# A change to a kernel

A Trainium2 kernel in Tile. Each change is traced through the code before it is run; then its result is given, and at the end why.

## The inputs

From the reference program:

~~~python
D_MODEL = 2048
BATCH = 1
SEQ = 256
DEPTH = 1
N_MIXERS = 2
GRID_W = 64
N_HEADS = 16
HEAD_DIM = D_MODEL // N_HEADS
WIN_H_MAX = 8
WIN_W = 16
CONV_WIDTH = 31
D_FF = 4 * D_MODEL
N_CONV_LAYERS = (DEPTH + N_MIXERS - 1) // N_MIXERS
N_NA_LAYERS = DEPTH // N_MIXERS
NORM_EPS = 1e-5
CHUNK = 64
HEAD_DIM_2 = 128
N_HEADS_SB = 8
N_HEADS_FOX = 8
W_SB = N_HEADS_SB * HEAD_DIM_2
W_FOX = N_HEADS_FOX * HEAD_DIM_2
MIX_WIDTH = W_SB + W_FOX
IN_COLS = 3 * W_SB + 3 * W_FOX + N_HEADS_FOX
D_FF_2 = 4 * D_MODEL
Q_BLOCK = 128
EPS = 1e-6
_drawn_inputs = setup_inputs
def setup_inputs(seed=0):
    out = dict(first_inputs(seed))
    for name, value in second_inputs(seed + 1).items():
        if name != "x":
            out[name + "_2"] = value
    return out
def setup_inputs(seed=0):
    import zlib
    import numpy as np
    out = dict(_drawn_inputs(seed))
    spreads = {}
    factors = {'norm_mix_g': 3.879,
     'norm_ffn_g': 2.925,
     'conv_b_pw1': 3.34,
     'conv_ln_g': 3.372,
     'conv_ln_b': 3.562,
     'conv_b_dw': 5.631,
     'conv_b_pw2': 5.415}
    for name, (base, spread) in spreads.items():
        noise = np.random.default_rng([zlib.crc32(name.encode()), seed]).standard_normal(out[name].shape)
        drawn = base * np.exp(spread * noise) if base else spread * noise
        out[name] = __import__('jax').numpy.asarray(drawn.astype(out[name].dtype))
    for name, factor in factors.items():
        out[name] = (out[name] * factor).astype(out[name].dtype)
    return out
~~~

## The kernel

This version passes the check below.

~~~python
from contextlib import ExitStack
import concourse.bass as bass
import concourse.tile as tile
from concourse import mybir
from concourse._compat import with_exitstack
from concourse.masks import make_identity
F32 = mybir.dt.float32
F32R = mybir.dt.float32r
AF = mybir.ActivationFunctionType
ALU = mybir.AluOpType
AX = mybir.AxisListType
PSUM = bass.MemoryType.PSUM
P = 128
T = 256
D = 2048
FF = 8192
KT = 31
PAD = 15
NB = 16
HD = 128
EPS1 = 1e-5
EPS2 = 1e-6
NEG = -3.0e38
N_PE = 4
N_PE_LAST = (10, 15)
LOADS = 3
SPLITS = 2
@with_exitstack
def kernel_body(
    ctx, tc, x, norm_mix_g, norm_ffn_g, final_norm_g, w_pw1, b_pw1, w_dw, b_dw,
    ln_g, ln_b, w_pw2, b_pw2, ffn_up, ffn_down, g_attn, w_in, b_f, g_out_sb,
    g_out_fox, w_out, g_mlp, w_up2, w_down2, g_final, out,
):
    nc = tc.nc
    x, out = x[0], out[0]
    norm_mix_g, norm_ffn_g, g_attn, g_mlp = (a[0] for a in (norm_mix_g, norm_ffn_g, g_attn, g_mlp))
    w_pw1, b_pw1, w_dw, b_dw, ln_g, ln_b, w_pw2, b_pw2 = (
        a[0] for a in (w_pw1, b_pw1, w_dw, b_dw, ln_g, ln_b, w_pw2, b_pw2))
    ffn_up, ffn_down, w_in, w_out, w_up2, w_down2 = (
        a[0] for a in (ffn_up, ffn_down, w_in, w_out, w_up2, w_down2))
    g_out_sb, g_out_fox = g_out_sb[0], g_out_fox[0]
    const = ctx.enter_context(tc.tile_pool(name="const", bufs=1))
    wpool = ctx.enter_context(tc.tile_pool(name="wpool", bufs=3))
    xpool = ctx.enter_context(tc.tile_pool(name="xpool", bufs=7))
    work = ctx.enter_context(tc.tile_pool(name="work", bufs=6))
    small = ctx.enter_context(tc.tile_pool(name="small", bufs=2))
    psum = ctx.enter_context(tc.tile_pool(name="psum", bufs=2, space=PSUM))
    def ps2(shape, name):
        return psum.tile(shape, F32, tag="ps2", name=name, bufs=2)
    def ps1(shape, name):
        return psum.tile(shape, F32, tag="ps1", name=name, bufs=4)
    def wk(shape, name):
        return work.tile(shape, F32, tag="wk", name=name)
    def xt_tile(name):
        return xpool.tile([P, 4, 2, T], F32R, tag="xt", name=name)
    state = {}
    ident = const.tile([P, P], F32, name="ident")
    ones = const.tile([P, P], F32, name="ones")
    ones_c = const.tile([P, P], F32, name="ones_c")
    fmask = const.tile([P, 3, P], F32, name="fmask")
    smask = const.tile([P, 3, P], F32, name="smask")
    tri = const.tile([P, P], F32, name="tri")
    col = const.tile([P, 4], F32, name="col")
    vt = const.tile([P, 176], F32, name="vt")
    wd = const.tile([P, NB, 32], F32, name="wd")
    bf16c = const.tile([16, 1], F32, name="bf16c")
    gcomb = const.tile([P, NB], F32, name="gcomb")
    res = const.tile([P, 2, D], F32, name="res")
    one_c, eps1_c, eps2_c, zero_c = (col[:, i:i + 1] for i in range(4))
    G_MIX, G_FFN, G_ATTN, G_MLP, G_FIN, B_DW, LN_G, LN_B = (16 * i for i in range(8))
    B_PW1, G_SB, G_FOX = 128, 160, 168
    def vcol(base, i):
        return vt[:, base + i:base + i + 1]
    def bcast_rows(v, name):
        t = xpool.tile([P, D], F32, tag="xt", name=name)
        nc.scalar.dma_start(out=t, in_=bass.AP(tensor=v.tensor, offset=v.offset, ap=[[0, P], [1, D]]))
        return t
    steps = []
    def unit_std(w, r0, c0):
        return ([(4, 512, 0, w[r0:r0 + 512, c0:c0 + 512])], "v")
    raws, parts = {}, {}
    def load(i):
        srcs, lo = steps[i][0]
        raw = wpool.tile([P, D], F32, tag="raw", name=f"raw{i}")
        for k, width, off, ap in srcs:
            dst = raw.rearrange("p (k c) -> p k c", k=k)
            n = ap.shape[1]
            nc.sync.dma_start(out=dst[:, :, off:off + n], in_=ap.rearrange("(k p) c -> p k c", p=P))
        raws[i] = raw
    def split(i):
        srcs, eng = steps[i][0]
        raw = raws.pop(i)
        hi = wpool.tile([P, D], F32R, tag="hi", name=f"hi{i}")
        lo = wpool.tile([P, D], F32R, tag="lo", name=f"lo{i}")
        nc.scalar.copy(hi, raw)
        e = nc.gpsimd if eng == "p" else nc.vector
        e.tensor_tensor(out=lo, in0=raw, in1=hi.bitcast(F32), op=ALU.subtract)
        k = srcs[0][0]
        parts[i] = (hi.rearrange("p (k c) -> p k c", k=k), lo.rearrange("p (k c) -> p k c", k=k))
    pending = []
    def defer(n, fn):
        pending.append([n, fn])
    def step(unit, fn):
        steps.append((unit, fn))
    def run_pending():
        for e in pending:
            e[0] -= 1
        while True:
            for j, e in enumerate(pending):
                if e[0] <= 0:
                    pending.pop(j)
                    e[1]()
                    break
            else:
                return
    def emit_all():
        nl = ns = 0
        for i, (unit, fn) in enumerate(steps):
            while nl < min(len(steps), i + LOADS + SPLITS):
                load(nl)
                nl += 1
                if ns < nl - LOADS:
                    split(ns)
                    ns += 1
            while ns < min(len(steps), i + SPLITS + 1):
                split(ns)
                ns += 1
            hi, lo = parts.pop(i)
            fn(hi, lo)
            run_pending()
        while pending:
            run_pending()
    mm = nc.tensor.matmul
    def split_act(src, hi, lo):
        nc.scalar.copy(hi, src)
        nc.vector.tensor_tensor(out=lo, in0=src, in1=hi.bitcast(F32), op=ALU.subtract)
    def transpose_chunk(src, h, c, gain, dst):
        pt = ps1([P, 4, P], f"pt{h}{c}")
        for k in range(4):
            nc.tensor.transpose(pt[:, k, :], src[:, k * P:(k + 1) * P], ident)
        xf = wk([P, 4, P], "xf")
        g = gain[:, 4 * c:4 * c + 4].unsqueeze(2).to_broadcast([P, 4, P])
        nc.vector.tensor_tensor(out=xf, in0=pt, in1=g, op=ALU.mult)
        split_act(xf, dst[:, :, 0, h * P:(h + 1) * P], dst[:, :, 1, h * P:(h + 1) * P])
    def newton(r, a, t):
        nc.vector.tensor_tensor(out=t, in0=r, in1=r, op=ALU.mult)
        nc.vector.tensor_tensor(out=t, in0=t, in1=a, op=ALU.mult)
        nc.vector.tensor_scalar(out=t, in0=t, scalar1=-0.5, scalar2=1.5, op0=ALU.mult, op1=ALU.add)
        nc.vector.tensor_tensor(out=r, in0=r, in1=t, op=ALU.mult)
    def rstd_of(ss, eps, name):
        a = small.tile([P, 2], F32, tag="rs_a", name="rs_a")
        t = small.tile([P, 2], F32, tag="rs_t", name="rs_t")
        r = small.tile([P, 2], F32, tag=name, name=name)
        nc.vector.tensor_reduce(out=a, in_=ss, axis=AX.X, op=ALU.add)
        nc.vector.tensor_scalar(out=a, in0=a, scalar1=1.0 / D, scalar2=eps, op0=ALU.mult, op1=ALU.add)
        nc.scalar.activation(out=t, in_=a, func=AF.Ln)
        nc.scalar.activation(out=r, in_=t, func=AF.Exp, scale=-0.5)
        newton(r, a, t)
        return r
    def sumsq(ss, h, c):
        junk = wk([P, 512], "junk")
        nc.scalar.activation(out=junk, in_=res[:, h, c * 512:(c + 1) * 512], func=AF.Square,
                             accum_out=ss[:, h, c:c + 1])
    def new_ss(name):
        return small.tile([P, 2, 4], F32, tag="ss", name=name, bufs=2)
    def ws_unit(ps, hi, lo, xt, kq, m0=0, nm=4):
        for m in range(nm):
            for k in range(4):
                wh, wl = hi[:, k, m * P:(m + 1) * P], lo[:, k, m * P:(m + 1) * P]
                o = ps[m]
                last = kq == 3 and k == 3
                if last:
                    mm(o[:, 0:T], wl, xt[:, k, 0, :], start=False, stop=False, skip_group_check=True)
                mm(o, wh, xt[:, k, :, :], start=(kq == 0 and k == 0), stop=last)
                if not last:
                    mm(o[:, 0:T], wl, xt[:, k, 0, :], start=False, stop=False, skip_group_check=True)
    def xs_unit(ps, hi, lo, xt, first, last):
        for h in range(2):
            tok = slice(h * P, (h + 1) * P)
            for k in range(4):
                xh, xl = xt[:, k, 0, tok], xt[:, k, 1, tok]
                mm(ps[h], xh, hi[:, k, :], start=(first and k == 0), stop=False)
                mm(ps[h], xh, lo[:, k, :], start=False, stop=False)
                mm(ps[h], xl, hi[:, k, :], start=False, stop=(last and k == 3))
    s1 = ExitStack()
    p1 = s1.enter_context(tc.tile_pool(name="stage1", bufs=1))
    def prologue():
        for h in range(2):
            for j in range(2):
                nc.sync.dma_start(out=res[:, h, j * 1024:(j + 1) * 1024],
                                  in_=x[h * P:(h + 1) * P, j * 1024:(j + 1) * 1024])
        make_identity(nc, ident)
        nc.vector.memset(col[:, 0:1], 1.0)
        nc.vector.memset(col[:, 1:2], EPS1)
        nc.vector.memset(col[:, 2:3], EPS2)
        nc.vector.memset(col[:, 3:4], 0.0)
        nc.vector.memset(ones, 1.0)
        va = wk([P, P], "va")
        vb = wk([P, P], "vb")
        for i, g in enumerate((norm_mix_g, norm_ffn_g, g_attn, g_mlp, final_norm_g, b_dw, ln_g, ln_b)):
            nc.scalar.dma_start(out=va[16 * i:16 * i + 16, :], in_=g.rearrange("(k p) -> k p", p=P))
        nc.scalar.dma_start(out=vb[0:32, :], in_=b_pw1.rearrange("(k p) -> k p", p=P))
        nc.scalar.dma_start(out=vb[32:40, :], in_=g_out_sb.rearrange("(k p) -> k p", p=P))
        nc.scalar.dma_start(out=vb[40:48, :], in_=g_out_fox.rearrange("(k p) -> k p", p=P))
        wdr = wpool.tile([P, D], F32, tag="raw", name="wdr")[0:KT, :]
        nc.scalar.dma_start(out=wdr, in_=w_dw)
        rowbc = bcast_rows(b_pw2, "bpw2")
        for j in range(2):
            nc.scalar.dma_start(out=bf16c[8 * j:8 * j + 8, :], in_=b_f.rearrange("o p -> p o"))
        ss0 = new_ss("ss0")
        for h in range(2):
            for c in range(4):
                sumsq(ss0, h, c)
        r = rstd_of(ss0, EPS1, "r0")
        pv = ps1([P, 512], "pv")
        nc.tensor.transpose(pv[:, 0:P], va, ident)
        nc.tensor.transpose(pv[:, P:176], vb[:48, :], ident[:48, :48])
        nc.scalar.copy(vt, pv[:, :176])
        xts = []
        for c in range(4):
            xt = xt_tile(f"xa{c}")
            xts.append(xt)
            for h in range(2):
                xn = wk([P, 512], "xn")
                src = res[:, h, c * 512:(c + 1) * 512]
                if h == 0:
                    nc.scalar.activation(out=xn, in_=src, func=AF.Copy, scale=r[:, h:h + 1])
                else:
                    nc.vector.tensor_scalar(out=xn, in0=src, scalar1=r[:, h:h + 1], scalar2=None, op0=ALU.mult)
                transpose_chunk(xn, h, c, vt[:, G_MIX:G_MIX + 16], xt)
        state["xa"] = xts
        pw = ps1([P, NB, 32], "pw")
        for cb in range(NB):
            nc.tensor.transpose(pw[:, cb, 0:KT], wdr[:, cb * P:(cb + 1) * P], ident[:KT, :KT])
        nc.vector.tensor_copy(wd[:, :, 0:KT], pw[:, :, 0:KT])
        for h in range(2):
            nc.gpsimd.tensor_tensor(out=res[:, h, :], in0=res[:, h, :], in1=rowbc, op=ALU.add)
        nc.gpsimd.memset(ones_c, 1.0 / 1024)
        nc.gpsimd.memset(fmask, 0.0)
        nc.gpsimd.memset(smask, 1.0)
        nc.gpsimd.memset(tri, -1.0)
        for b in (0, 2):
            nc.gpsimd.affine_select(out=fmask[:, b, :], in_=fmask[:, b, :], pattern=[[-1, P]],
                                    compare_op=ALU.is_ge, fill=NEG, base=0, channel_multiplier=1)
            nc.gpsimd.affine_select(out=smask[:, b, :], in_=smask[:, b, :], pattern=[[1, P]],
                                    compare_op=ALU.is_ge, fill=0.0, base=-1, channel_multiplier=-1)
        nc.gpsimd.affine_select(out=tri, in_=tri, pattern=[[-1, P]], compare_op=ALU.is_ge,
                                fill=0.0, base=0, channel_multiplier=1)
    xs_t = p1.tile([P, NB, T], F32, name="xs_t")
    u_t = [p1.tile([P, 2, T + 2 * PAD], F32, name=f"u{i}") for i in range(3)]
    acc0 = p1.tile([P, T], F32, name="acc0")
    acc1 = p1.tile([P, T], F32, name="acc1")
    acc2 = p1.tile([P, T], F32, name="acc2")
    s_bc = p1.tile([P, T], F32, name="s_bc")
    delta = p1.tile([P, T], F32, name="delta")
    lnr = p1.tile([P, T], F32, name="lnr")
    groups = [(2 * i, 2 * i + 1) for i in range(7)] + [(14,), (15,)]
    def glu(gi, ps):
        cbs = groups[gi]
        u = u_t[gi % 3]
        for i, cb in enumerate(cbs):
            sg = wk([P, T], "sg")
            nc.scalar.activation(out=sg, in_=ps[:, 2 + i, :], func=AF.Sigmoid, bias=vcol(B_PW1, 16 + cb))
            nc.vector.scalar_tensor_tensor(out=u[:, i, PAD:PAD + T], in0=ps[:, i, :], scalar=vcol(B_PW1, cb),
                                           in1=sg, op0=ALU.add, op1=ALU.mult)
    def diags(gi):
        cbs = groups[gi]
        n = N_PE if len(cbs) == 2 else N_PE_LAST[gi - 7]
        dg = []
        for i, cb in enumerate(cbs):
            for j in range(n):
                if len(dg) % 8 == 0:
                    t = p1.tile([P, 8, P], F32, tag="dg", name=f"dg{gi}", bufs=3)
                d = t[:, len(dg) % 8, :]
                nc.scalar.activation(out=d, in_=ident, func=AF.Copy, scale=wd[:, cb, j:j + 1])
                dg.append(d)
        return dg
    def stats(xs, last=False):
        sq = wk([P, T], "sq")
        nc.scalar.activation(out=sq, in_=xs, func=AF.Square)
        if not last:
            nc.gpsimd.tensor_tensor(out=acc1, in0=acc1, in1=xs, op=ALU.add)
            nc.gpsimd.tensor_tensor(out=acc2, in0=acc2, in1=sq, op=ALU.add)
        return sq
    def conv(gi):
        cbs = groups[gi]
        u = u_t[gi % 3]
        dg = state.pop(("dg", gi))
        ca = ps1([P, 2, T], f"ca{gi}")
        if len(cbs) == 2:
            n = N_PE
            for i in range(2):
                for j in range(n):
                    mm(ca[:, i, :], dg[i * n + j], u[:, i, j:j + T], start=(j == 0), stop=(j == n - 1))
            for j in range(n, KT):
                for i, cb in enumerate(cbs):
                    nc.vector.scalar_tensor_tensor(out=ca[:, i, :], in0=u[:, i, j:j + T],
                                                   scalar=wd[:, cb, j:j + 1], in1=ca[:, i, :],
                                                   op0=ALU.mult, op1=ALU.add)
            for i, cb in enumerate(cbs):
                v = xs_t[:, cb, :]
                if cb < 8:
                    nc.scalar.activation(out=v, in_=ca[:, i, :], func=AF.Identity, bias=vcol(B_DW, cb))
                    nc.gpsimd.tensor_tensor(out=acc0, in0=acc0, in1=v, op=ALU.add)
                else:
                    nc.vector.scalar_tensor_tensor(out=v, in0=ca[:, i, :], scalar=vcol(B_DW, cb), in1=s_bc,
                                                   op0=ALU.add, op1=ALU.subtract)
                    stats(v)
            if gi == 3:
                sp = ps1([P, T], "sp")
                mm(sp, ones_c, acc0, start=True, stop=True)
                nc.scalar.copy(s_bc, sp)
                nc.gpsimd.memset(ones_c, 1.0 / D)
                for cb in range(8):
                    nc.gpsimd.tensor_tensor(out=xs_t[:, cb, :], in0=xs_t[:, cb, :], in1=s_bc, op=ALU.subtract)
                    stats(xs_t[:, cb, :])
        else:
            cb = cbs[0]
            n = N_PE_LAST[gi - 7]
            for j in range(n):
                mm(ca[:, 0, :], dg[j], u[:, 0, j:j + T], start=(j == 0), stop=(j == n - 1))
            a = [wk([P, T], f"cv{i}") for i in range(2)]
            for j in range(n, KT):
                i = (j - n) % 2
                w = wd[:, cb, j:j + 1]
                src = u[:, 0, j:j + T]
                if j == n:
                    nc.vector.tensor_scalar(out=a[0], in0=src, scalar1=w, scalar2=vcol(B_DW, cb),
                                            op0=ALU.mult, op1=ALU.add)
                else:
                    nc.vector.scalar_tensor_tensor(out=a[i], in0=src, scalar=w, in1=s_bc if j == n + 1 else a[i],
                                                   op0=ALU.mult, op1=ALU.subtract if j == n + 1 else ALU.add)
            nc.vector.tensor_tensor(out=a[0], in0=a[0], in1=a[1], op=ALU.add)
            nc.vector.tensor_tensor(out=xs_t[:, cb, :], in0=ca[:, 0, :], in1=a[0], op=ALU.add)
            state["sq", cb] = stats(xs_t[:, cb, :], last=True)
    def layer_norm():
        e = ps1([P, 2, T], "lne")
        for i, rows in enumerate(((acc1, xs_t[:, 14, :], xs_t[:, 15, :]),
                                  (acc2, state.pop(("sq", 14)), state.pop(("sq", 15))))):
            for j, rr in enumerate(rows):
                mm(e[:, i, :], ones_c, rr, start=(j == 0), stop=(j == 2))
        nc.scalar.copy(delta, e[:, 0, :])
        a, t = wk([P, T], "ln_a"), wk([P, T], "ln_t")
        nc.vector.tensor_tensor(out=t, in0=delta, in1=delta, op=ALU.mult)
        nc.vector.scalar_tensor_tensor(out=a, in0=e[:, 1, :], scalar=EPS1, in1=t, op0=ALU.add, op1=ALU.subtract)
        nc.scalar.activation(out=t, in_=a, func=AF.Ln)
        nc.scalar.activation(out=lnr, in_=t, func=AF.Exp, scale=-0.5)
        newton(lnr, a, t)
        ys = [xt_tile(f"y{q}") for q in range(4)]
        for cb in range(NB):
            t = wk([P, T], "ln_x")
            nc.vector.tensor_tensor(out=t, in0=xs_t[:, cb, :], in1=delta, op=ALU.subtract)
            nc.vector.tensor_tensor(out=t, in0=t, in1=lnr, op=ALU.mult)
            y = wk([P, T], "ln_y")
            nc.scalar.activation(out=y, in_=t, func=AF.Silu, bias=vcol(LN_B, cb), scale=vcol(LN_G, cb))
            split_act(y, ys[cb // 4][:, cb % 4, 0, :], ys[cb // 4][:, cb % 4, 1, :])
        state["y"] = ys
    def stage1_group(gi):
        cbs = groups[gi]
        if len(cbs) == 2:
            for kq in range(4):
                c0 = cbs[0] * P
                unit = ([(4, 512, 0, w_pw1[kq * 512:(kq + 1) * 512, c0:c0 + 256]),
                         (4, 512, 256, w_pw1[kq * 512:(kq + 1) * 512, D + c0:D + c0 + 256])], "p")
                def fn(hi, lo, kq=kq):
                    if kq == 0:
                        state["pw1"] = ps2([P, 4, T], f"pw1_{gi}")
                        state["dg", gi] = diags(gi)
                    ps, xt = state["pw1"], state["xa"][kq]
                    for m in range(4):
                        for k in range(4):
                            wh, wl = hi[:, k, m * P:(m + 1) * P], lo[:, k, m * P:(m + 1) * P]
                            first = kq == 0 and k == 0
                            last = kq == 3 and k == 3
                            mm(ps[:, m, :], wh, xt[:, k, 0, :], start=first and m % 2 == 0, stop=False,
                               skip_group_check=True)
                            mm(ps[:, m, :], wh, xt[:, k, 1, :], start=False, stop=False, skip_group_check=True)
                            mm(ps[:, m, :], wl, xt[:, k, 0, :], start=False, stop=last, skip_group_check=True)
                    if kq == 3:
                        glu(gi, ps)
                        defer(2, lambda: conv(gi))
                step(unit, fn)
        else:
            for kq in range(2):
                c0 = cbs[0] * P
                unit = ([(8, 256, 0, w_pw1[kq * 1024:(kq + 1) * 1024, c0:c0 + P]),
                         (8, 256, P, w_pw1[kq * 1024:(kq + 1) * 1024, D + c0:D + c0 + P])], "p")
                def fn(hi, lo, kq=kq):
                    if kq == 0:
                        state["pw1"] = ps2([P, 4, T], f"pw1_{gi}")
                        state["dg", gi] = diags(gi)
                    ps = state["pw1"]
                    for m in range(2):
                        for k in range(8):
                            xt = state["xa"][(kq * 8 + k) // 4]
                            wh, wl = hi[:, k, m * P:(m + 1) * P], lo[:, k, m * P:(m + 1) * P]
                            o = ps[:, 2 * m, :]
                            mm(o, wh, xt[:, k % 4, 0, :], start=(kq == 0 and k == 0), stop=False)
                            mm(o, wh, xt[:, k % 4, 1, :], start=False, stop=False)
                            mm(o, wl, xt[:, k % 4, 0, :], start=False, stop=(kq == 1 and k == 7))
                    if kq == 1:
                        glu(gi, ps)
                        if gi == 7:
                            defer(1, lambda: conv(gi))
                        else:
                            conv(gi)
                            layer_norm()
                step(unit, fn)
    def post_chunk(c, ss, gain, xts, delay):
        for h in range(2):
            sumsq(ss, h, c)
        def tr():
            xt = xt_tile("xn")
            for h in range(2):
                transpose_chunk(res[:, h, c * 512:(c + 1) * 512], h, c, gain, xt)
            xts.append(xt)
            if len(xts) == 4 and "after" in state:
                state.pop("after")()
        defer(delay, tr)
    def pw2():
        def evac(ps, c):
            for h in range(2):
                r = res[:, h, c * 512:(c + 1) * 512]
                nc.vector.tensor_tensor(out=r, in0=ps[h], in1=r, op=ALU.add)
            if c == 0:
                state["ss"] = new_ss("ss1")
                state["xt"] = []
            post_chunk(c, state["ss"], vt[:, G_FFN:G_FFN + 16], state["xt"], 1)
            if c == 3:
                r = rstd_of(state["ss"], EPS1, "r1")
                r2 = small.tile([P, 2], F32, tag="rsq", name="rsq1")
                nc.vector.tensor_tensor(out=r2, in0=r, in1=r, op=ALU.mult)
                state["rsq"] = r2
                s1.close()
        order = [(q, c) for q in range(4) for c in (0, 1)] + [(q, c) for c in (2, 3) for q in range(4)]
        for q, c in order:
            def fn(hi, lo, q=q, c=c):
                if q == 0:
                    if c < 2:
                        state["pp", c] = [ps1([P, 512], f"pp{c}{h}") for h in range(2)]
                    else:
                        t = ps2([P, 2, 512], f"pp{c}")
                        state["pp", c] = [t[:, h, :] for h in range(2)]
                ps = state["pp", c]
                xs_unit(ps, hi, lo, state["y"][q], q == 0, q == 3)
                if q == 3:
                    evac(ps, c)
            step(unit_std(w_pw2, q * 512, c * 512), fn)
    def ffn(w_u, w_d, tail):
        NG = FF // 512
        def up(g):
            for kq in range(4):
                def fn(hi, lo, kq=kq):
                    if kq == 0:
                        state["up"] = [ps2([P, 2, 512], f"up{i}") for i in range(2)]
                    pss = state["up"]
                    ws_unit([pss[m // 2][:, m % 2, :] for m in range(4)], hi, lo, state["xt"][kq], kq)
                    if kq == 3:
                        act = xt_tile("act")
                        for i in range(2):
                            ps = pss[i]
                            t = wk([P, 2, T], "u_t")
                            nc.scalar.copy(t, ps[:, :, T:2 * T])
                            z = wk([P, 2, T], "u_z")
                            nc.vector.tensor_tensor(out=z, in0=ps[:, :, 0:T], in1=t, op=ALU.add)
                            nc.vector.scalar_tensor_tensor(out=z, in0=z, scalar=0.0, in1=z, op0=ALU.max, op1=ALU.mult)
                            split_act(z, act[:, 2 * i:2 * i + 2, 0, :], act[:, 2 * i:2 * i + 2, 1, :])
                        state["act", g] = act
                step(unit_std(w_u, kq * 512, g * 512), fn)
        def down(g):
            for c in range(4):
                def fn(hi, lo, c=c):
                    ps = [ps1([P, 512], f"dn{h}") for h in range(2)]
                    xs_unit(ps, hi, lo, state["act", g], True, True)
                    for h in range(2):
                        r = res[:, h, c * 512:(c + 1) * 512]
                        nc.vector.scalar_tensor_tensor(out=r, in0=ps[h], scalar=state["rsq"][:, h:h + 1], in1=r,
                                                       op0=ALU.mult, op1=ALU.add)
                    if g == NG - 1:
                        tail(c)
                    if c == 3:
                        state.pop(("act", g))
                step(unit_std(w_d, g * 512, c * 512), fn)
        up(0)
        for g in range(NG):
            if g + 1 < NG:
                up(g + 1)
            down(g)
    def ffn1_tail(c):
        if c == 0:
            state["ss"] = new_ss("ss2")
            state["xt"] = []
            nc.vector.tensor_tensor(out=gcomb, in0=vt[:, G_FIN:G_FIN + 16], in1=vt[:, G_ATTN:G_ATTN + 16], op=ALU.mult)
            state["row"] = bcast_rows(final_norm_g, "gfin1")
        post_chunk(c, state["ss"], gcomb, state["xt"], 1)
        if c == 3:
            state["r1"] = rstd_of(state["ss"], EPS1, "r1")
            state["after"] = second_norm
    def second_norm():
        r1, rowbc = state["r1"], state.pop("row")
        ss = new_ss("ss3")
        for c in range(4):
            for h in range(2):
                r = res[:, h, c * 512:(c + 1) * 512]
                nc.vector.scalar_tensor_tensor(out=r, in0=r, scalar=r1[:, h:h + 1], in1=rowbc[:, c * 512:(c + 1) * 512],
                                               op0=ALU.mult, op1=ALU.mult)
                sumsq(ss, h, c)
        r2 = rstd_of(ss, EPS2, "r2")
        rt = small.tile([P, 2], F32, tag="rt", name="rt")
        nc.vector.tensor_tensor(out=rt, in0=r1, in1=r2, op=ALU.mult)
        state["rt"] = rt
        pr = ps1([P, T], "pr")
        for h in range(2):
            dgr = wk([P, P], "dgr")
            nc.vector.tensor_scalar(out=dgr, in0=ident, scalar1=rt[:, h:h + 1], scalar2=None, op0=ALU.mult)
            mm(pr[:, h * P:(h + 1) * P], ones, dgr, start=True, stop=True)
        rb = state["ap"].tile([P, 2, T], F32, name="rb")
        nc.scalar.copy(rb[:, 0, :], pr)
        nc.scalar.activation(out=rb[:, 1, :], in_=pr, func=AF.Copy, scale=float(HD) ** -0.5)
        state["rb"] = rb
    s2 = ExitStack()
    def open_attention():
        ap = s2.enter_context(tc.tile_pool(name="attn", bufs=1))
        state["ap"] = ap
        wf = ap.tile([P, NB, 8], F32, name="wf")
        nc.scalar.dma_start(out=wf, in_=w_in[:, 6144:6152].rearrange("(k p) c -> p k c", p=P))
        state["wf"] = wf
    def forget_gate():
        ap, wf = state["ap"], state["wf"]
        pf = ps1([P, T], "pf")
        for kb in range(NB):
            rep = ap.tile([P, 16, 8], F32, tag="wfr", name="wfr", bufs=2)
            nc.vector.tensor_copy(rep, wf[:, kb, :].unsqueeze(1).to_broadcast([P, 16, 8]))
            wh = ap.tile([P, P], F32R, tag="wfh", name="wfh", bufs=2)
            wl = ap.tile([P, P], F32R, tag="wfl", name="wfl", bufs=2)
            split_act(rep.rearrange("p a b -> p (a b)"), wh, wl)
            xt = state["xt"][kb // 4]
            k = kb % 4
            mm(pf, wh, xt[:, k, 0, :], start=(kb == 0), stop=False)
            mm(pf, wh, xt[:, k, 1, :], start=False, stop=False)
            mm(pf, wl, xt[:, k, 0, :], start=False, stop=(kb == NB - 1))
        f = wk([16, T], "f_a")
        a = wk([16, T], "f_b")
        c16 = ap.tile([16, T], F32, name="c16")
        nc.vector.tensor_tensor(out=f, in0=pf[0:16, :], in1=state["rb"][0:16, 0, :], op=ALU.mult)
        nc.vector.tensor_scalar(out=f, in0=f, scalar1=bf16c, scalar2=None, op0=ALU.add)
        nc.scalar.activation(out=a, in_=f, func=AF.Abs)
        nc.scalar.activation(out=a, in_=a, func=AF.Exp, scale=-1.0)
        nc.scalar.activation(out=a, in_=a, func=AF.Ln, bias=one_c[0:16, :])
        nc.vector.scalar_tensor_tensor(out=f, in0=f, scalar=0.0, in1=a, op0=ALU.min, op1=ALU.subtract)
        nc.vector.memset(a, 1.0)
        nc.vector.tensor_tensor_scan(out=c16, data0=a, data1=f, initial=0.0, op0=ALU.mult, op1=ALU.add)
        state["c16"] = c16
    def attention(kind, grp, qk, v, mt):
        ap = state["ap"]
        qT, kT = qk
        out_steps = []
        for pair in range(2):
            st = {}
            heads = (2 * pair, 2 * pair + 1)
            def z_step(heads=heads, st=st):
                for h in heads:
                    z = ps1([P, 3, P], f"z{h}")
                    if kind == "fox":
                        hh = 4 * grp + h
                        lr = [wk([16, T], t) for t in ("lf", "rf")]
                        nc.vector.tensor_scalar(out=lr[0], in0=state["c16"], scalar1=ident[0:16, hh:hh + 1],
                                                scalar2=ident[0:16, 8 + hh:9 + hh], op0=ALU.mult, op1=ALU.subtract)
                        nc.vector.tensor_scalar(out=lr[1], in0=state["c16"], scalar1=ident[0:16, 8 + hh:9 + hh],
                                                scalar2=ident[0:16, hh:hh + 1], op0=ALU.mult, op1=ALU.add)
                        mm(z[:, 0, :], qT[:, h, 0:P], kT[:, h, 0:P], start=True, stop=False)
                        mm(z[:, 0, :], lr[0][:, 0:P], lr[1][:, 0:P], start=False, stop=True)
                        o = z[:, 1:3, :]
                        mm(o, qT[:, h, P:T], kT[:, h, :], start=True, stop=False)
                        mm(o, lr[0][:, P:T], lr[1], start=False, stop=True)
                        zm = ap.tile([P, 3, P], F32, tag="at", name="zm", bufs=6)
                        nc.vector.tensor_tensor(out=zm, in0=z, in1=fmask, op=ALU.add)
                        mx = small.tile([P, 2], F32, tag="mx", name="mx")
                        nc.vector.tensor_reduce(out=mx[:, 0:1], in_=zm[:, 0, :], axis=AX.X, op=ALU.max)
                        nc.vector.tensor_reduce(out=mx[:, 1:2], in_=zm[:, 1:3, :], axis=AX.XY, op=ALU.max)
                        nc.vector.tensor_scalar(out=mx, in0=mx, scalar1=-1.0, scalar2=None, op0=ALU.mult)
                        sm = small.tile([P, 2], F32, tag="sm", name="sm")
                        pe = ap.tile([P, 3, P], F32, tag="at", name="pe", bufs=6)
                        nc.scalar.activation(out=pe[:, 0, :], in_=zm[:, 0, :], func=AF.Exp, bias=mx[:, 0:1],
                                             accum_out=sm[:, 0:1])
                        nc.scalar.activation(out=pe[:, 1:3, :], in_=zm[:, 1:3, :], func=AF.Exp, bias=mx[:, 1:2],
                                             accum_out=sm[:, 1:2])
                        nc.vector.reciprocal(out=sm, in_=sm)
                        nc.vector.tensor_scalar(out=pe[:, 0, :], in0=pe[:, 0, :], scalar1=sm[:, 0:1], scalar2=None,
                                                op0=ALU.mult)
                        nc.vector.tensor_scalar(out=pe[:, 1:3, :], in0=pe[:, 1:3, :], scalar1=sm[:, 1:2], scalar2=None,
                                                op0=ALU.mult)
                        st["p", h] = pe
                    else:
                        mm(z[:, 0:2, :], kT[:, h, 0:P], qT[:, h, :], start=True, stop=True, skip_group_check=True)
                        mm(z[:, 2, :], kT[:, h, P:T], qT[:, h, P:T], start=False, stop=True, skip_group_check=True)
                        e = ap.tile([P, 3, P], F32, tag="at", name="e", bufs=6)
                        nc.scalar.activation(out=e, in_=z, func=AF.Abs)
                        nc.scalar.activation(out=e, in_=e, func=AF.Exp, scale=-1.0)
                        nc.scalar.activation(out=e, in_=e, func=AF.Ln, bias=one_c)
                        nc.vector.scalar_tensor_tensor(out=e, in0=z, scalar=0.0, in1=e, op0=ALU.max, op1=ALU.add)
                        nc.vector.tensor_tensor(out=e, in0=e, in1=smask, op=ALU.mult)
                        st["e", h] = e
                        st["z", h] = z
            def mid_step(heads=heads, st=st):
                for h in heads:
                    if kind == "fox":
                        pe = st["p", h]
                        pt = ps1([P, 3, P], "pT")
                        for b in range(3):
                            nc.tensor.transpose(pt[:, b, :], pe[:, b, :], ident)
                        a = ap.tile([P, 3, P], F32, tag="at", name="pTs", bufs=6)
                        nc.scalar.copy(a, pt)
                    else:
                        z, e = st["z", h], st["e", h]
                        mm(z[:, 0:2, :], tri, e[:, 0:2, :], start=False, stop=True, skip_group_check=True)
                        mm(z[:, 2, :], tri, e[:, 2, :], start=False, stop=True, skip_group_check=True)
                        mm(z[:, 1, :], state["negones"], e[:, 2, :], start=False, stop=True, skip_group_check=True)
                        a = ap.tile([P, 3, P], F32, tag="at", name="a", bufs=6)
                        nc.scalar.activation(out=a, in_=z, func=AF.Exp)
                        nc.vector.tensor_tensor(out=a, in0=a, in1=smask, op=ALU.mult)
                    st["a", h] = a
            def av_step(heads=heads, st=st):
                o = ps1([P, 2, T], "o")
                for i, h in enumerate(heads):
                    a = st["a", h]
                    if kind == "fox":
                        b01, b2 = a[:, 0:2, :], a[:, 2, :]
                    else:
                        b01, b2 = a[:, 0:2, :], a[:, 2, :]
                    mm(o[:, i, :], v[:, 0, h * HD:(h + 1) * HD], b01, start=(i == 0), stop=True, skip_group_check=True)
                    mm(o[:, i, P:T], v[:, 1, h * HD:(h + 1) * HD], b2, start=False, stop=True, skip_group_check=True)
                sq = wk([P, 2, T], "osq")
                nc.scalar.activation(out=sq, in_=o, func=AF.Square)
                st["o"], st["sq"] = o, sq
            def norm_step(heads=heads, st=st):
                o, sq = st["o"], st["sq"]
                m = ps1([P, 2, T], "om")
                mm(m, state["ones_h"], sq, start=True, stop=True)
                l, r, t = wk([P, 2, T], "hl"), wk([P, 2, T], "hr"), wk([P, 2, T], "ht")
                nc.scalar.activation(out=l, in_=m, func=AF.Ln, bias=eps2_c)
                nc.scalar.activation(out=r, in_=l, func=AF.Exp, scale=-0.5)
                nc.vector.tensor_tensor(out=t, in0=r, in1=r, op=ALU.mult)
                nc.vector.scalar_tensor_tensor(out=t, in0=m, scalar=EPS2, in1=t, op0=ALU.add, op1=ALU.mult)
                nc.vector.tensor_scalar(out=t, in0=t, scalar1=-0.5, scalar2=1.5, op0=ALU.mult, op1=ALU.add)
                nc.vector.tensor_tensor(out=r, in0=r, in1=t, op=ALU.mult)
                for i, h in enumerate(heads):
                    g = vcol(G_FOX if kind == "fox" else G_SB, 4 * grp + h)
                    nc.vector.scalar_tensor_tensor(out=l[:, i, :], in0=o[:, i, :], scalar=g, in1=r[:, i, :],
                                                   op0=ALU.mult, op1=ALU.mult)
                split_act(l, mt[:, heads[0]:heads[0] + 2, 0, :], mt[:, heads[0]:heads[0] + 2, 1, :])
            out_steps += [z_step, mid_step, av_step, norm_step]
        return out_steps
    GROUPS = (("fox", 0), ("fox", 1), ("sb", 0), ("sb", 1))
    def mixer():
        def proj(kind, grp, gi):
            base = 0 if kind == "sb" else 3072
            for which in (0, 1):
                for kq in range(4):
                    def fn(hi, lo, kq=kq, which=which):
                        ap = state["ap"]
                        if kq == 0:
                            state["pj"] = [ps2([P, 2, 512], f"pj{i}") for i in range(2)]
                        pss = state["pj"]
                        ws_unit([pss[m // 2][:, m % 2, :] for m in range(4)], hi, lo, state["xt"][kq], kq)
                        if kq == 3:
                            dst = ap.tile([P, 4, T], F32, tag="qk", name=f"qk{which}", bufs=4)
                            rb = state["rb"][:, 1 - which:2 - which, :].to_broadcast([P, 2, T])
                            for i in range(2):
                                t = wk([P, 2, T], "q_t")
                                nc.scalar.copy(t, pss[i][:, :, T:2 * T])
                                nc.vector.tensor_tensor(out=t, in0=pss[i][:, :, 0:T], in1=t, op=ALU.add)
                                nc.vector.tensor_tensor(out=dst[:, 2 * i:2 * i + 2, :], in0=t, in1=rb, op=ALU.mult)
                            state["qk", gi, which] = dst
                            if gi == 0 and which == 0:
                                defer(1, forget_gate)
                    step(unit_std(w_in, kq * 512, base + 1024 * which + 512 * grp), fn)
            for kq in range(4):
                def fn(hi, lo, kq=kq):
                    ap = state["ap"]
                    if kq == 0:
                        state["pjv"] = [ps1([P, 512], f"pv{h}") for h in range(2)]
                    xs_unit(state["pjv"], hi, lo, state["xt"][kq], kq == 0, kq == 3)
                    if kq == 3:
                        v = ap.tile([P, 2, 512], F32, tag="v", name="v", bufs=2)
                        for h in range(2):
                            nc.scalar.activation(out=v[:, h, :], in_=state["pjv"][h], func=AF.Copy,
                                                 scale=state["rt"][:, h:h + 1])
                        mt = xt_tile("mt")
                        state["mt", gi] = mt
                        sts = attention(kind, grp, (state["qk", gi, 0], state["qk", gi, 1]), v, mt)
                        for n, s in zip((1, 2, 3, 4, 5, 6, 7, 8), sts):
                            defer(n, s)
                step(unit_std(w_in, kq * 512, base + 2048 + 512 * grp), fn)
        for gi, (kind, grp) in enumerate(GROUPS):
            proj(kind, grp, gi)
        rows = {0: 1024, 1: 1536, 2: 0, 3: 512}
        for c in range(4):
            for gi in range(3):
                def fn(hi, lo, gi=gi, c=c):
                    if gi == 0:
                        state["wo"] = [ps1([P, 512], f"wo{h}") for h in range(2)]
                    xs_unit(state["wo"], hi, lo, state["mt", gi], gi == 0, gi == 2)
                    if gi == 2:
                        for h in range(2):
                            r = res[:, h, c * 512:(c + 1) * 512]
                            nc.vector.tensor_tensor(out=r, in0=state["wo"][h], in1=r, op=ALU.add)
                step(unit_std(w_out, rows[gi], c * 512), fn)
        for c in range(4):
            def fn(hi, lo, c=c):
                ps = [ps1([P, 512], f"wo{h}") for h in range(2)]
                xs_unit(ps, hi, lo, state["mt", 3], True, True)
                for h in range(2):
                    r = res[:, h, c * 512:(c + 1) * 512]
                    nc.vector.tensor_tensor(out=r, in0=ps[h], in1=r, op=ALU.add)
                if c == 0:
                    state["ss"] = new_ss("ss4")
                    state["xt"] = []
                post_chunk(c, state["ss"], vt[:, G_MLP:G_MLP + 16], state["xt"], 1)
                if c == 3:
                    r = rstd_of(state["ss"], EPS2, "r1")
                    r2 = small.tile([P, 2], F32, tag="rsq", name="rsq2")
                    nc.vector.tensor_tensor(out=r2, in0=r, in1=r, op=ALU.mult)
                    state["rsq"] = r2
            step(unit_std(w_out, rows[3], c * 512), fn)
    def ffn2_tail(c):
        if c == 0:
            state["ss"] = new_ss("ss5")
            state["row"] = bcast_rows(g_final, "gfin2")
        rowbc = state["row"]
        for h in range(2):
            sumsq(state["ss"], h, c)
        for h in range(2):
            r = res[:, h, c * 512:(c + 1) * 512]
            nc.vector.tensor_tensor(out=r, in0=r, in1=rowbc[:, c * 512:(c + 1) * 512], op=ALU.mult)
        if c == 3:
            r = rstd_of(state["ss"], EPS2, "r1")
            for cc in range(2):
                for h in range(2):
                    v = res[:, h, cc * 1024:(cc + 1) * 1024]
                    if h == 0:
                        nc.scalar.activation(out=v, in_=v, func=AF.Copy, scale=r[:, h:h + 1])
                    else:
                        nc.vector.tensor_scalar(out=v, in0=v, scalar1=r[:, h:h + 1], scalar2=None, op0=ALU.mult)
                    eng = nc.sync if h == 0 else nc.scalar
                    eng.dma_start(out=out[h * P:(h + 1) * P, cc * 1024:(cc + 1) * 1024], in_=v)
    for gi in range(len(groups)):
        stage1_group(gi)
    pw2()
    ffn(ffn_up, ffn_down, ffn1_tail)
    mixer()
    ffn(w_up2, w_down2, ffn2_tail)
    first_ffn = steps[48][1]
    def opened(hi, lo):
        open_attention()
        ones_h = state["ap"].tile([P, P], F32, name="ones_h")
        nc.gpsimd.memset(ones_h, 1.0 / HD)
        negones = state["ap"].tile([P, P], F32, name="negones")
        nc.gpsimd.memset(negones, -1.0)
        state["ones_h"], state["negones"] = ones_h, negones
        first_ffn(hi, lo)
    steps[48] = (steps[48][0], opened)
    with tc.manual_schedule():
        nc.gpsimd.memset(acc0, 0.0)
        nc.gpsimd.memset(acc1, 0.0)
        nc.gpsimd.memset(acc2, 0.0)
        for u in u_t:
            nc.gpsimd.memset(u, 0.0)
        prologue()
        emit_all()
    s2.close()
_INS = ["x", "norm_mix_g", "norm_ffn_g", "final_norm_g", "conv_w_pw1", "conv_b_pw1", "conv_w_dw",
        "conv_b_dw", "conv_ln_g", "conv_ln_b", "conv_w_pw2", "conv_b_pw2", "ffn_w_up", "ffn_w_down",
        "g_attn_2", "w_in_2", "b_f_2", "g_out_sb_2", "g_out_fox_2", "w_out_2", "g_mlp_2", "w_up_2",
        "w_down_2", "g_final_2"]
_OUTS = [((1, 256, 2048), "float32")]
def kernel(**inputs):
    import numpy as _np
    import concourse.bacc as _bacc
    import concourse.tile as _tile
    from concourse import mybir as _mybir
    from concourse.bass_utils import run_bass_kernel_spmd as _run
    nc = _bacc.Bacc("TRN2", target_bir_lowering=False, num_devices=1)
    arrays, args = {}, []
    for name in _INS:
        a = _np.ascontiguousarray(inputs[name])
        arrays[f"in_{name}_dram"] = a
        args.append(nc.dram_tensor(f"in_{name}_dram", a.shape, _mybir.dt.from_np(a.dtype), kind="ExternalInput").ap())
    for i, (shape, dtype) in enumerate(_OUTS):
        dt = _mybir.dt.from_np(_np.dtype(dtype))
        args.append(nc.dram_tensor(f"out_{i}_dram", shape, dt, kind="ExternalOutput").ap())
    with _tile.TileContext(nc) as tc:
        kernel_body(tc, *args)
    r = _run(nc, [arrays], core_ids=[0])
    got = tuple(r.results[0][f"out_{i}_dram"] for i in range(len(_OUTS)))
    return got[0]
~~~

## The check

Each version is built for the chip and then run in the instruction-level simulator with its race detector on. The run must end, and the outputs must be finite and agree with the reference within bounds. A version can fail by a data race, a semaphore race, a deadlock, NaN or inf, wrong values, a read of memory that it has not written, or a refusal by the build. The simulator fills memory that was never written with NaN and refuses most reads of bytes that still belong to an earlier tile. Tile gives a tile its slot at its first write; tiles of one tag take their slots in the order in which the code first writes them, while other ready work may be reordered; a deadlock over slots is found when the kernel is built.

## Change 1, to the kernel above

~~~diff
--- before.py
+++ after.py
@@ -297,6 +297,13 @@
                     nc.vector.scalar_tensor_tensor(out=ca[:, i, :], in0=u[:, i, j:j + T],
                                                    scalar=wd[:, cb, j:j + 1], in1=ca[:, i, :],
                                                    op0=ALU.mult, op1=ALU.add)
+            defer(4, lambda: conv_out(gi, ca))
+        else:
+            state["dgl", gi] = dg
+            conv_last(gi, ca)
+    def conv_out(gi, ca):
+        cbs = groups[gi]
+        if True:
             for i, cb in enumerate(cbs):
                 v = xs_t[:, cb, :]
                 if cb < 8:
@@ -314,7 +321,9 @@
                 for cb in range(8):
                     nc.gpsimd.tensor_tensor(out=xs_t[:, cb, :], in0=xs_t[:, cb, :], in1=s_bc, op=ALU.subtract)
                     stats(xs_t[:, cb, :])
-        else:
+    def conv_last(gi, ca):
+        cbs, u, dg = groups[gi], u_t[gi % 3], state.pop(("dgl", gi))
+        if True:
             cb = cbs[0]
             n = N_PE_LAST[gi - 7]
             for j in range(n):
~~~

### Trace

1. The hunks.
   - Hunk 1 ends the pair branch of `conv` with `defer(4, lambda: conv_out(gi, ca))`. The else branch stores `state["dgl", gi] = dg` and calls `conv_last(gi, ca)`. The drain of `ca` (PSUM tag "ps1", 4 slots) into `xs_t`, `acc0`, `acc1` and `acc2` moves into `conv_out`.
   - Hunk 2 puts the single-block code in `conv_last`, which takes `cbs, u, dg` afresh.

2. Names. `conv_out` uses `gi`, `ca`, `cbs`, `xs_t`, `s_bc`, `ones_c` and `stats`, all arguments or outer names. `conv_last` pops "dgl" right after `conv` stores it, and sets its own `n` and `cb`. The lambda captures one `conv` call's locals, so each deferral keeps its own `ca`. No name is missing, and no operand or engine changes.

3. Timing of a pair. Group gi owns steps 4gi to 4gi+3. `defer(2, lambda: conv(gi))` is appended in the fn of step 4gi+3. `run_pending` counts it to 1 after that fn and to 0 after step 4gi+4, where `conv(gi)` runs. The new entry is appended inside the `while True` loop, after that round's decrements, so it keeps 4 and reaches 0 after step 4gi+8.
   - gi=0: conv after step 4, conv_out after step 8.
   - gi=3: conv after step 16, conv_out after step 20.
   - gi=6: conv after step 28, conv_out after step 32.

4. Do `conv_out(gi)` and `conv(gi+1)`, both due after step 4gi+8, come in the wrong order? The list is scanned from its head. `conv_out(gi)` was appended at step 4gi+4, `conv(gi+1)` at 4gi+7, so the drain is traced first. At most one older pair's `ca` is then open, and `sp` of gi=3 is a second ps1 tile. Four slots hold that.

5. Is `s_bc` ready for blocks 8 and up? `conv_out(3)` after step 20 writes it with `nc.scalar.copy(s_bc, sp)`. `conv_out(4)` reads it after step 24, and `conv_last` reads it from step 29. By then `acc0` has received blocks 0 to 7 through conv_out 0 to 3. The order holds. The taps from `u_t` are still read in `conv`, so the reuse of `u_t[gi % 3]` is as before.

6. The tail. Group 7 has steps 28 and 29, group 8 has 30 and 31. `defer(1, lambda: conv(gi))` at step 29 reaches 0 after that same step, so `conv(7)` and its `conv_last` run there. At step 31, kq == 1 of gi=8 runs `conv(gi)` and then `layer_norm()` directly inside fn, before that step's `run_pending`. Is `conv_out(6)` done by then? Its count is 4 after step 28, 3 after 29, 2 after 30, and 1 after the round that follows step 31's fn. It runs after step 32, the first `pw2` step. So `layer_norm` is traced first.

7. What `layer_norm` reads. For cb=12 and 13, `in0=xs_t[:, cb, :]` in the `tensor_tensor` subtract has no earlier writer: the only writer of these two blocks is the else arm in `conv_out(6)`, `nc.vector.scalar_tensor_tensor(out=v, ...)`. `xs_t` is a bufs=1 tile of `stage1`, and the prologue memsets cover only `acc0`, `acc1`, `acc2` and `u_t`. The tile exists already, through blocks 0 to 11, but these 2 × 256 fp32 columns per partition were not written. Dependencies follow traced accesses, so the later write can only be ordered behind this read, and the read meets unwritten bytes.

8. The statistics too: `acc1` and `acc2` enter the `ones_c` matmuls without blocks 12 and 13, as `stats(v)` for them also comes after step 32. Those values are finite but wrong, and precede the cb=12 read without stopping the run.

9. Could slots jam first? At the tail the ps1 order is ca6, ca7, ca8, lne, and then pp00 and pp01 at step 32, while ca6 is still open. ca7 and ca8 are already drained by `conv_last`, so a free-slot allocator has two places. Even waiting on ca6, its drain depends on nothing pp00 produces. Whether slots rotate strictly is not printed, so a small deadlock chance remains.

10. Weighing. The read of `xs_t[:, 12, :]` before `conv_out(6)` follows from the step counts on every schedule. It should appear as a read of never-written memory, whose NaN filling would otherwise pass through Silu into `y` and the output. The incomplete statistics rank behind it, and the slot jam is only possible. The forecast is a failure by reading unwritten memory.

Verdict before the run: it reads memory that it has not written, or goes out of bounds (chance of passing: 2 in 100).

### Result

The version read memory that it had not written, or went out of bounds.

~~~text
RuntimeError: Attempt to read data for sbuf tensor xs_t_88 (id: 18) accessed memory that's uninitialized
~~~

## Trying a fix

Steps 6 to 8 found it: the message's `xs_t_88` is `xs_t`, and the unwritten bytes are likely block 12's. A repair must trace `conv_out(6)` before `layer_norm`. Count 1 for group 6 alone does so ahead of `conv(7)`, keeping the longer deferral elsewhere.

~~~diff
--- before.py
+++ after.py
@@ -298,5 +298,5 @@
                                                    scalar=wd[:, cb, j:j + 1], in1=ca[:, i, :],
                                                    op0=ALU.mult, op1=ALU.add)
-            defer(4, lambda: conv_out(gi, ca))
+            defer(4 if gi < 6 else 1, lambda: conv_out(gi, ca))
         else:
             state["dgl", gi] = dg
~~~

`conv_out(6)` is appended after step 28 and runs after step 29, ahead of `conv(7)` in the list. Blocks 12 and 13 and their sums then precede `layer_norm` at step 31. The order of the "wk" tiles from group 7 on is that of the passing kernel. Groups 0 to 5 still hold one `ca` across four steps, within four ps1 slots. A fault hidden in those longer holds is the remaining, small risk. Chance of passing: 94 in 100.

The patched version passed the check.

The pass confirms that the early drain of group 6 cures the fault; it was not run on a chip. It gives up three steps of that group's deferral. A count of 2 there would also precede step 31 by the code. The forecast's "from group 7 on" is false for one tile: group 7's `sg` now precedes the `sq` tiles of blocks 12 and 13, where the passing kernel has it behind them.

## Why change 1 failed

Dependencies follow emission order, and a write emitted after a read cannot feed it; that comes from Tile's tracking of traced accesses, and the NaN filling from the stated check. Before the change the drain stood inside `conv`, so group 6 was drained after step 28.

By the code a chip would be harmed too: `layer_norm` would normalise stale bytes, with incomplete statistics (not run).

The trace in hindsight. The forecast was right, and step 6 decided it.

Step 2 counts `cbs` among the arguments or outer names; `conv_out` sets it itself by `cbs = groups[gi]`, so its finding that no name is missing stands.

Step 7 has one false phrase, "the prologue memsets cover only `acc0`, `acc1`, `acc2` and `u_t`". Those memsets stand before `prologue()`, in the `tc.manual_schedule()` block; `prologue` itself memsets `col`, `ones`, `ones_c`, `fmask`, `smask` and `tri`. None covers `xs_t`, so the finding stands.

Step 9 left open how ps1 slots rotate. The error is a read in the simulator, so the build ended and found no slot deadlock. Step 8's second fault, the incomplete sums, is absent from the patched version by its order of emission.

To carry over. When a drain is deferred by a step count, recount the last groups, where steps per group shrink and a consumer is called directly inside a step, and check that every drain is emitted before the first reader of what it writes.
